# A change to a kernel

A Trainium2 kernel in raw Bass. Each change is traced through the code before it is run; then its result is given, and at the end why.

## The inputs

From the reference program:

~~~python
D_MODEL = 2048
BATCH = 1
SEQ = 256
DEPTH = 1
MIX_WIDTH = D_MODEL
POOL_WIDTH = MIX_WIDTH // 2
POOL_WINDOWS = (2, 4, 8, 16)
POOL_GROUP = POOL_WIDTH // len(POOL_WINDOWS)
ATTN_WIDTH = MIX_WIDTH - POOL_WIDTH
HEAD_DIM = 128
N_HEADS = ATTN_WIDTH // HEAD_DIM
DILATED_PATTERNS = ((128, 1), (512, 4), (2048, 16))
MAX_WINDOW = max(w for w, _ in DILATED_PATTERNS)
Q_BLOCK = 128
IN_WIDTH = POOL_WIDTH + 3 * ATTN_WIDTH
D_FF = 4 * D_MODEL
NORM_EPS = 1e-6
N_BRANCH = 4
BRANCH_WIDTH = 512
EPS = 1e-6
N_MOD = 6
DA_HEADS = 4
DA_QK_DIM = 64
DA_V_DIM = 128
N_BUCKETS = 32
MAX_DISTANCE = 128
ML_HEADS = 4
ML_DIM = 128
ML_CONV = 4
GLA_HEADS = 4
GLA_DK = 64
GLA_DV = 128
GLA_RANK = 16
GLA_TAU = 16.0
CHUNK = 64
S5_CH = 16
S5_GROUPS = BRANCH_WIDTH // S5_CH
S5_STATE = 64
FFN_HIDDEN = -(-(8 * D_MODEL) // (3 * 256)) * 256
DA_QK_W = DA_HEADS * 2 * DA_QK_DIM
DA_V_W = DA_HEADS * DA_V_DIM
ML_W = ML_HEADS * ML_DIM
GLA_K_W = GLA_HEADS * GLA_DK
GLA_V_W = GLA_HEADS * GLA_DV
def setup_inputs(seed=0):
    out = dict(first_inputs(seed))
    for name, value in second_inputs(seed + 1).items():
        if name != "x":
            out[name + "_2"] = value
    return out
def setup_inputs(seed=0):
    import zlib
    import numpy as np
    out = dict(_drawn_inputs(seed))
    spreads = {}
    factors = {'ada_b_2': 3.315,
     'norm_g_2': 7.569,
     'gla_ba_2': 6.012,
     's5_a_re_2': 64.0,
     's5_a_im_2': 64.0,
     's5_log_dt_2': 64.0,
     's5_b_re_2': 64.0,
     's5_b_im_2': 64.0,
     's5_c_re_2': 64.0,
     's5_c_im_2': 64.0,
     's5_glu_b_2': 64.0,
     'b_gate_2': 36.443,
     'rel_bias_2': 7.784}
    for name, (base, spread) in spreads.items():
        noise = np.random.default_rng([zlib.crc32(name.encode()), seed]).standard_normal(out[name].shape)
        drawn = base * np.exp(spread * noise) if base else spread * noise
        out[name] = __import__('jax').numpy.asarray(drawn.astype(out[name].dtype))
    for name, factor in factors.items():
        out[name] = (out[name] * factor).astype(out[name].dtype)
    return out
~~~

## The kernel

This version passes the check below. Parts that the changes do not touch are left out, as marked.

~~~python
from contextlib import ExitStack
import numpy as np
import concourse.bass as bass
from concourse import mybir
F32 = mybir.dt.float32
F32R = mybir.dt.float32r
ALU = mybir.AluOpType
ACT = mybir.ActivationFunctionType
AX_X = mybir.AxisListType.X
P = 128
S = 256
D = 2048
KT = D // P
# ... lines 14 to 16 left out
UK = 2
COLS = 512
FT = COLS // P
RAW = 4
LEAD = 4
UA = KT // UK
UB = FT // UK
D_FF = 4 * D
FFN = 5632
# ... lines 26 to 32 stand in the diff
UG = UA // 2
OUT_ORDER = [(c, UG * half + q) for c, half in OUT_GROUPS for q in ((2, 3, 0, 1) if (c, half) == (0, 0) else range(UG))]
OUT_LAST = [UG * OUT_GROUPS.index((c, 1)) + UG - 1 for c in range(4)]
R_END_H = H_FFN + 3 * FFN_SUPER
POOL_WINDOWS = (2, 4, 8, 16)
POOL_PAD = max(POOL_WINDOWS)
# ... lines 39 to 46 stand in the diff
    POOL_BUFS[_g] = [(_next + i) % 2 for i in range(POOL_WINDOWS[_g].bit_length() - 1)]
    _next = 1 - POOL_BUFS[_g][-1]
POOL_END = {50: 2, 53: 3, 57: 0, 58: 1}
SCORES_AT = (25, 28, 31, 34, 41, 44, 47, 50)
# ... lines 51 to 55 left out
LAM_INIT = 0.8 - 0.6 * float(np.exp(-0.3 * 0))
# ... lines 57 to 75 left out
ADA_RING = 4
# ... lines 77 to 97 left out
WIDE_K, WIDE_COLS = 2 * UK, COLS // 2
IN2_SLOT = {}
_slot = 0
# ... lines 101 to 127 left out
X_PIECES = ((0, 2), (2, 4), (4, 8), (8, 16))
# ... lines 129 to 143 left out
def s5_in_blocks(inputs):
    blocks = np.zeros((S5_TILES, 8, S5_CH, 2, 4, 2, S5_STATE), np.float32)
    for part, n in enumerate(("s5_b_re_2", "s5_b_im_2")):
        b = np.reshape(inputs[n], (S5_TILES, 4, 2, S5_STATE, S5_CH))
# ... lines 148 to 150 left out
    return blocks.reshape(S5_TILES, P, 2 * 4 * P)
def small_columns(inputs):
    w = np.reshape(inputs["w_in_2"], (SMALL_UNITS, SMALL_K, P, -1)).transpose(0, 2, 1, 3)
    o = np.zeros((SMALL_UNITS, P, SMALL_K, P), np.float32)
    for at, col, n in ((0, COL_GATES, BR_HEADS), (32, COL_GATES + BR_HEADS, BR_HEADS), (64, COL_GLA_A, GLA_RANK)):
        o[:, :, :, at:at + n] = w[:, :, :, col:col + n]
    return o
def wide_columns(inputs):
# ... lines 159 to 164 stand in the diff
    p = np.arange(P)[:, None]
    for qt, (at, keys) in enumerate(((0, P), (P, S))):
        d = qt * P + p - np.arange(keys)[None, :]
        n = np.zeros(d.shape)
# ... lines 169 to 171 left out
        c["dist"][:, at:at + keys] = np.where(n > 0, -d, NEG)
    j, t = np.arange(P)[:, None], np.arange(P)[None, :]
    for i, level in enumerate(GLA_LEVELS):
        c["levels"][:, i * P:(i + 1) * P] = ((t // level) % 2 == 1) & (j // level == t // level - 1)
    c["causal"][:] = np.where(j >= t, 0.0, NEG)
    for g, w in enumerate(POOL_WINDOWS):
        c["poolfix"][:, g * POOL_PAD:(g + 1) * POOL_PAD] = w / np.minimum(np.arange(POOL_PAD) + 1, w)
# ... lines 179 to 185 left out
    large = exact + (np.log(np.maximum(n, 1) / exact) / np.log(MAX_DISTANCE / exact) * (N_BUCKETS - exact)).astype(int)
    bucket = np.where(n < exact, n, np.minimum(large, N_BUCKETS - 1))
# ... lines 188 to 192 left out
    return np.concatenate([c[n] for n in CONST], axis=1)
SEMS = """first_in first_hi const_in gain_turned gain_ready vec_in tokens_in small_in x_turned cs_ready lam_sums exps_ready
bias_psum bias_copied bias_in hi_ready lo_ready unit_done drained0 drained1 sq_ready sq_summed sum_ready
var_ready std_ready hop_hi hop_ready tok_sums tok_var tok_guess half_done inv_psum xT_ready gain_rows wide_in mix_read
pool_w_in pool_summed pooled pool_psum pool_ready a_scores a_masked a_negmax a_exp a_probs a_probsT_psum a_probsT
a_out_psum a_out hid_sq hid_turned hid_hi hid_ready ada_used mod_summed mod_ready gates_ready d_scores
d_masked d_negmax d_exp d_probs d_probsT_psum d_probsT d_out_psum d_out branch_ready hn_sq hn_sum
hn_var hn_std m_conv m_silu m_absz m_log m_rows m_bc m_BT m_qk m_A m_E m_S m_ST_psum m_ST m_out_psum
# ... lines 201 to 208 stand in the diff
    sem = {n: ctx.enter_context(nc.semaphore(n)) for n in SEMS}
    x_in = [ctx.enter_context(nc.semaphore(f"x_in{i}")) for i in range(4)]
    raw_landed = [ctx.enter_context(nc.semaphore(f"raw_landed{i}")) for i in range(RAW)]
    ada_landed = [ctx.enter_context(nc.semaphore(f"ada_landed{i}")) for i in range(ADA_RING)]
    drained = [sem["drained0"], sem["drained1"]]
# ... lines 214 to 216 left out
    hop = sb("hop_part", [P, KT, 2, S], F32R)
    hop_hi, hop_lo = hop[:, :, 0], hop[:, :, 1]
    hid_hi = sb("hid_hi_part", [P, 2, FT, S], F32R)
    hid_lo = sb("hid_lo_part", [P, 2, FT, S], F32R)
    w_raw = sb("w_raw", [P, RAW, UK, COLS])
    w_hi = sb("w_hi", [P, LEAD, UK, COLS], F32R)
    w_lo = sb("w_lo", [P, LEAD, UK, COLS], F32R)
# ... lines 224 to 257 left out
    SETS = [(PS[0], PS[1]), (PS[2], PS[3])]
# ... lines 259 to 264 left out
    def T(t, n=None):
        return arena[:, t, :] if n is None else arena[:, t:t + n, :]
    def flat(ap):
        return ap.rearrange("p a b -> p (a b)")
# ... lines 269 to 318 left out
    SUM_X, SUM_MLP, SUM_MID, SUM_Y, SUM_MIX, SUM_FFN, SUM_POOL, SUM_HEADS = range(8)
    SUM_BRANCH = {1: SUM_POOL, 2: SUM_HEADS}
    def inverse(i, t):
        return tok_inv[:, TT * i + t:TT * i + t + 1]
    def units(w):
        return w.rearrange("(q k p) n -> q p k n", p=P, k=UK)
    w_in, w_out, w_up, w_down = (units(a[n][0]) for n in ("w_in", "w_out", "w_up", "w_down"))
# ... lines 326 to 335 left out
    def _(sp):
        def load_x(i):
            k0, k1 = X_PIECES[i]
            sp.dma_start(T(XT + k0, k1 - k0), x_by_dim[:, k0:k1]).then_inc(x_in[i], 16)
# ... lines 340 to 342 left out
        def load(R, j, src, cond=True):
            if cond:
                sp.wait_ge(sem["lo_ready"], R * 8 + (j - RAW + 1))
            sp.dma_start(w_raw[:, j % RAW], src).then_inc(raw_landed[j % RAW], 16)
        def load_gate_rows(g):
            sp.wait_ge(sem["gate_bias"], g + 1)
            sp.dma_start(gate_raw, a["b_gate_2"][0][g // 4, part(g % 4)].partition_broadcast(P)).then_inc(sem["gate_rows_in"], 16)
# ... lines 350 to 361 left out
        sp.dma_start(vecs[:, 0:KT], columns[:, 0:KT]).then_inc(sem["vec_in"], 16)
        first = slice(IN_ORDER[0] * COLS, (IN_ORDER[0] + 1) * COLS)
        sp.dma_start(w_raw[:, 0, 0], w_in[0, :, 0, first]).then_inc(sem["first_in"], 16)
        sp.dma_start(w_raw[:, 0, 1], w_in[0, :, 1, first]).then_inc(raw_landed[0], 16)
        load_x(1)
        for q in range(1, RAW):
            load(0, q, w_in[q, :, :, first], cond=False)
            if q < 3:
                load_x(q + 1)
        sp.dma_start(vecs[:, KT:], columns[:, KT:]).then_inc(sem["tokens_in"], 16)
        for g in range(2):
            for j in range(4 * UA):
                if g == 0 and j < RAW:
# ... lines 375 to 381 stand in the diff
                    sp.dma_start(const[:], consts).then_inc(sem["const_in"], 16)
        for j in range(4 * UA):
            ada(ADA_OUT, j, G_OUT, ada_cols(G_OUT))
            c, q = OUT_ORDER[j]
            load(R_OUT, j, w_out[q, :, :, c * COLS:(c + 1) * COLS])
        for q in range(UA):
            load(R_MLP, q, w_up[q, :, :, 0:COLS])
# ... lines 389 to 409 left out
        def load_small(q):
            sp.wait_ge(sem["lo_ready"], in2_before(3, q))
            for k in range(0, SMALL_K, UK):
                sp.dma_start(small(w_raw, q)[:, k:k + UK], small_in[q, :, k:k + UK]).then_inc(raw_landed[q], 16)
        for c, q in IN2_UNITS:
# ... lines 415 to 419 left out
            else:
                col = in2_col(c)
                if (c, q) >= (4, 0):
                    sp.wait_ge(sem["lo_ready"], in2_before(c, q))
# ... lines 424 to 468 left out
    def _(pe):
        def mm(o, w, r, start=True, stop=True):
            return nc.tensor.matmul(o, w, r, start=start, stop=stop, skip_group_check=True)
        def unit(R, j, s, hi, lo, k0, first, last, ftiles=FT):
            pe.wait_ge(sem["lo_ready"], R * 8 + (j + 1))
            slot = j % LEAD
# ... lines 475 to 481 left out
            m.then_inc(sem["unit_done"], 1)
        def early_unit(j, s, last):
            def place(f):
                return SETS[s][f // 2][:, (f % 2) * S:(f % 2 + 1) * S], slice(f * P, (f + 1) * P)
            slot = j % LEAD
# ... lines 487 to 494 left out
            pe.wait_ge(sem["hi_ready"], R_IN * 8 + (j + 1))
            for k in range(1 if j == 0 else 0, UK):
                high(k)
            pe.wait_ge(sem["lo_ready"], R_IN * 8 + (j + 1))
# ... lines 499 to 502 left out
            m.then_inc(sem["unit_done"], 1)
        def token_unit(R, j, s, hi, lo, k0, first, last):
            pe.wait_ge(sem["lo_ready"], R * 8 + (j + 1))
            slot = j % LEAD
# ... lines 507 to 512 left out
            m.then_inc(sem["unit_done"], 1)
        def token_half(j, s, t, hi, lo, k0, first, last, keep=0):
            o, rows = SETS[s][t][:], slice(t * P, (t + 1) * P)
            wh, wl = (held(b, j) for b in (hid_hi, hid_lo)) if j < keep else (b[:, j % LEAD] for b in (w_hi, w_lo))
# ... lines 517 to 521 left out
        def chunk(R, j0, H, s, hi=hop_hi, lo=hop_lo, nu=UA, ftiles=FT, ready=None, between=None):
# ... lines 523 to 529 left out
        def token_chunk(R, j0, H, s, hi=hop_hi, lo=hop_lo, nu=UA, ready=None, between=None):
            pe.wait_ge(drained[s], H + 1)
            for q in range(nu):
                if ready:
                    ready(q)
                token_unit(R, j0 + q, s, hi, lo, UK * q, q == 0, q == nu - 1)
                if between:
                    between(j0 + q)
        def wide_chunk(c, between):
            for q in range(UA):
                i, k0 = IN2_SLOT[c] + q // (UA // 2), WIDE_K * q % KT
                if q % (UA // 2) == 0:
                    pe.wait_ge(drained[i % 2], H_IN2 + i // 2 + 1)
                pe.wait_ge(sem["lo_ready"], in2_done(c, q))
                wh, wl = (flat(w[:, q % LEAD]).rearrange("p (k n) -> p k n", k=WIDE_K) for w in (w_hi, w_lo))
                tiles = [(SETS[i % 2][f], k, slice(f * P, (f + 1) * P)) for f in range(2) for k in range(WIDE_K)]
                for o, k, cols in tiles:
                    mm(o[:], wh[:, k, cols], flat(hop[:, k0 + k]), start=k0 + k == 0, stop=False)
                for o, k, cols in tiles:
# ... lines 549 to 554 stand in the diff
                pe.wait_ge(sem["var_ready"], n - 1)
            for t in range(TT):
                m = mm(PS[4][:, t:t + 1], T(BRANCH_SQ[n])[:, t * P:(t + 1) * P], ones[:, 0:1])
            m.then_inc(sem["sum_ready"], 1)
        def normed(n):
            return lambda q: pe.wait_ge(sem["hop_ready"], HOP[n] + UK * (q + 1))
# ... lines 561 to 574 left out
        def scores(o, q, k):
            mm(o[:, 0:P], q[:, 0:P], k[:, 0:P])
            return mm(o[:, P:CW], q[:, P:S], k[:, 0:S])
# ... lines 578 to 581 left out
        def weighted_values(o, v, pt):
            mm(o[:, 0:S], v[:, 0:P], pt[:, 0:S], stop=False)
            return mm(o[:, P:S], v[:, P:S], pt[:, S:CW], start=False)
        def turn_pair(o, src):
# ... lines 586 to 592 stand in the diff
            for g, bank in zip(groups, banks):
                pe.wait_ge(sem["pooled"], POOL_ORDER.index(g) + 1)
                for f in range(2):
                    for c in range(2):
                        m = mm(PS[bank][:, f * S:(f + 1) * S], pool_w[:, 2 * g + c, f * P:(f + 1) * P], T(2 * g + c),
                               start=c == 0 and f == 0, stop=c == 1)
                m.then_inc(sem["pool_psum"], 1)
        def first_mixer(u):
            if u == 14:
                pe.wait_ge(sem["inverse_ready"], 1)
                for t in range(TT):
                    m = mm(PS[4][:, t * P:(t + 1) * P], ones[:], span(46, t * P, P))
                m.then_inc(sem["inv_psum"], 1)
            if u == 17:
                pe.wait_ge(drained[0], H_IN + 2)
                pe.wait_ge(sem["const_in"], 16)
                pe.wait_ge(sem["small_in"], 16 * N_SMALL)
                mm(PS[4][0:BR_HEADS, 0:384], bias_table, C("rowsel", n=384)[BROWS, :]).then_inc(sem["bias_psum"], 1)
# ... lines 611 to 635 left out
                pool_product(POOL_ORDER[2:4], (6, 7))
        pe.wait_ge(drained[0], H_IN + 1)
        for q in range(UA):
            normed(0)(q)
# ... lines 640 to 646 stand in the diff
                if i == 0:
                    stored(7)
                for h in range(2):
                    g = 2 * i + h
# ... lines 651 to 654 left out
            for c in range(3):
                if u == OUT_LAST[c] + (3 if c == 0 else 2):
                    i = OUT_GROUPS.index((c, 1))
# ... lines 658 to 671 left out
        def down(R, j0, H, s0, par, ready, between=None):
# ... lines 673 to 676 left out
        def last_rows(q):
            if q == 3:
                pe.wait_ge(drained[1], H_MLP + 1)
# ... lines 680 to 687 left out
        token_chunk(R_MLP, 0, H_MLP, 0, ready=last_rows)
        with pe.Fori(0, MLP_SUPER // 2 - 1) as i:
            R, H = R_MLP + 1 + 4 * i, H_MLP + 5 * i
# ... lines 691 to 694 left out
        R, H = R_MLP + 29, H_MLP + 35
        token_chunk(R, 0, H, 1)
        down(R, 8, H + 1, 0, 0, MLP_SUPER - 1, between=turn_at(11, MLP_SUPER - 1))
        def turn_half(n, t, src):
            pe.wait_ge(sem["rows_ready"], ROW_SETS[n] + t + 1)
# ... lines 700 to 706 left out
        def turn_rest(n, c, src):
            pe.wait_ge(sem["rows_ready"], ROW_SETS[n] + c + 1)
            pe.wait_ge(sem["xT_ready"], KEPT[n] + STAGGER + 2 * (c - 1))
            turn_chunk(n, c, src, ((4, 5), (6, 7))[c % 2])
        def staggered_chunk(n, R, H, src, between=None):
            pe.wait_ge(drained[0], H + 1)
            for t in range(TT):
                for q in range(STAGGER):
                    if t == 0:
                        if q == 3:
                            turn_half(n, 1, src)
                        pe.wait_ge(sem["lo_ready"], R * 8 + (q + 1))
# ... lines 719 to 722 left out
                    if t == 1:
                        m.then_inc(sem["unit_done"], 1)
            for q in range(STAGGER, UA):
                pe.wait_ge(sem["hop_ready"], HOP[n] + UK * (q + 1))
# ... lines 727 to 730 left out
        def tiled_down(R, j0, H, hi, lo, before_last=None):
            for t in range(TT):
                for q in range(STAGGER):
                    n, k = 2 + q // UB, q % UB
                    if t == 0:
                        if k == 0:
                            pe.wait_ge(drained[n % 2], H + 1)
                        pe.wait_ge(sem["lo_ready"], R * 8 + (j0 + q + 1))
# ... lines 739 to 741 left out
                    if t == 1:
                        m.then_inc(sem["unit_done"], 1)
# ... lines 744 to 756 left out
        pe.wait_ge(drained[1], H_IN2 + IN2_SLOT[3] // 2 + 1)
        for q in range(SMALL_UNITS):
            pe.wait_ge(sem["lo_ready"], in2_done(3, q))
# ... lines 760 to 765 left out
            m.then_inc(sem["unit_done"], 2)
        def attention_steps(h):
            def steps(u):
                q = u % UA
                if q == 0:
                    for c in range(2):
                        pe.wait_ge(drained[c], H_IN2 + 4 - c)
# ... lines 773 to 847 left out
        def gla_steps(u):
            if u % 4 == 2 and u // 4 < GLA_STEPS:
# ... lines 850 to 855 left out
                q0, k0 = (28, 30) if level == 0 else (44, 46)
# ... lines 857 to 908 left out
        def s5_steps(g):
            for t in range(S5_TILES):
                slot = S5_SLOT[t]
# ... lines 912 to 939 left out
                pe.wait_ge(sem["merged_kept"], n)
# ... lines 941 to 945 left out
            m.then_inc(sem["merged_turned"], 1)
        for i in range(4):
            R, H = R_GATE + 5 * i, H_GATE + 4 * i
# ... lines 949 to 952 left out
                pe.wait_ge(sem["gate_bias"], g + 2)
# ... lines 954 to 968 left out
        for q in range(UA - STAGGER, UA):
            pe.wait_ge(sem["lo_ready"], R_OUT2 * 8 + (3 * UA + q + 1))
            m = token_half(3 * UA + q, 1, 0, hop_hi, hop_lo, UK * q, False, q == UA - 1)
        m.then_inc(sem["half_done"], 1)
        for q in range(UA - STAGGER, UA):
            m = token_half(3 * UA + q, 1, 1, hop_hi, hop_lo, UK * q, False, q == UA - 1)
            m.then_inc(sem["unit_done"], 1)
# ... lines 976 to 979 left out
        def ffn_step(R, H, at, par, m, between=None):
# ... lines 981 to 987 left out
        R, H = R_FFN + 2 + 6 * PAIRS, H_FFN + 1 + 6 * PAIRS
# ... lines 989 to 1003 left out
    def _(act):
        def copy(o, i, scale=1.0):
            return nc.scalar.activation(o, i, ACT.Copy, scale=scale)
        def split(R, j, first=False, cols=COLS):
            act.wait_ge(raw_landed[j % RAW], (R * (8 // RAW) + j // RAW) * 16 + 16)
            if not first:
                act.wait_ge(sem["unit_done"], R * 8 + (j - LEAD + 1))
            copy(w_hi[:, j % LEAD, :, 0:cols], w_raw[:, j % RAW, :, 0:cols]).then_inc(sem["hi_ready"], 1)
# ... lines 1012 to 1014 left out
        def halves(ap):
            return ap.rearrange("p (a b) -> p a b", a=2)
# ... lines 1017 to 1022 left out
        def branch_hi(first, n, name):
            for k in range(first, first + n):
                copy(hop_hi[:, k], T(k), scale=vec(name, k % BRANCH_TILES)).then_inc(sem["hop_hi"], 1)
# ... lines 1026 to 1048 left out
        def then(ins):
            chained[0] += 1
            ins.then_inc(sem["act_chain"], 1)
            act.wait_ge(sem["act_chain"], chained[0])
        def inverse_root(o, v):
            return nc.scalar.activation(o, v, ACT.Abs_reciprocal_sqrt)
        def hi_pair(n, b):
            act.wait_ge(sem["xT_ready"], TURNED[n] + b // 2 + 1)
            copy(hop_hi[:, 2 * b:2 * b + 2], T(XT + 2 * b, 2)).then_inc(sem["hop_hi"], 2)
        DT, MAG, THR, SIN, HALF = 0, 1, 2, 3, 4
        act.wait_ge(sem["cleared"], 1)
        copy(tok_guess[:, 0:1], ones[:, 0:1])
        act.wait_ge(sem["vec_in"], 16)
        for b in range(KT // 2):
# ... lines 1063 to 1067 left out
            m.then_inc(sem["hop_hi"], 2)
            if b == 0:
                act.wait_ge(sem["first_in"], 16)
                copy(w_hi[:, 0, 0], w_raw[:, 0, 0]).then_inc(sem["first_hi"], 1)
                act.wait_ge(raw_landed[0], 16)
                act.wait_ge(sem["first_hi"], 1)
                copy(w_hi[:, 0, 1], w_raw[:, 0, 1]).then_inc(sem["hi_ready"], 1)
            else:
                split(R_IN, b, first=b < LEAD)
        def first_mixer(u):
# ... lines 1078 to 1114 left out
            for i, first in enumerate((0, 2)):
                if u == (57, 59)[i]:
                    for g, bank in zip(POOL_ORDER[first:first + 2], ((4, 5), (6, 7))[i]):
                        act.wait_ge(sem["pool_psum"], POOL_ORDER.index(g) + 1)
# ... lines 1119 to 1122 left out
            if u == 60:
                act.wait_ge(sem["pool_ready"], 4)
                branch_hi(4, 4, "pool_out_norm_g")
                branch_hi(0, 4, "pool_out_norm_g")
# ... lines 1127 to 1135 stand in the diff
            if j == 0:
                act.wait_ge(sem["a_out"], HEADS // 2)
                branch_hi(8, 4, "attn_out_norm_g")
                squares(2, 0, 8)
            if j in (2, 3):
                act.wait_ge(sem["a_out_psum"], HEADS // 2 + j - 1)
                copy(T(8 + 2 * j, 2), halves(PS[(7, 5)[j - 2]][:])).then_inc(sem["a_out"], 1)
# ... lines 1143 to 1158 left out
            if 0 <= b < 6:
                act.wait_ge(sem["unit_done"], R_OUT * 8 + 3 * UA + b + 1)
# ... lines 1161 to 1184 left out
        for j in range(UA):
            split(R_MLP, j + LEAD)
            if j == 0:
                act.wait_ge(drained[1], H_MLP + 1)
# ... lines 1189 to 1195 left out
        act.wait_ge(sem["inverse_ready"], 2)
# ... lines 1197 to 1213 left out
        def both_squares():
            act.wait_ge(drained[0], H_IN2)
            act.wait_ge(sem["s_spilled"], 16 * S5_TILES)
            token_square(SUM_MID, 0, x_tok, 16)
            act.wait_ge(sem["half_gained"], 1)
            return token_square(SUM_Y, 0, Y_TOK, 20)
        def half_square(n, t, spare):
            k = 2 * t + n - 2
            cols = part(n)
            act.wait_ge(sem["half_added"], k + 1)
            nc.scalar.activation(span(spare, 0, COLS), x_tok[:, t, cols], ACT.Square, accum_out=sums[:, SUM_MID, t, n:n + 1])
            act.wait_ge(sem["half_gained"], 2 + k + 1)
# ... lines 1226 to 1231 left out
        def hi_half(n, t, b):
            cols = slice(t * P, (t + 1) * P)
            act.wait_ge(sem["xT_ready"], KEPT[n] + STAGGER * t + b + 1)
            copy(hop_hi[:, 2 * b:2 * b + 2, cols], T(XT + 2 * b, 2)[:, :, cols]).then_inc(sem["hop_hi"], 1)
# ... lines 1236 to 1243 left out
        def hi_rest(n, b):
            act.wait_ge(sem["xT_ready"], KEPT[n] + 2 * STAGGER + b - 4 + 1)
            copy(hop_hi[:, 2 * b:2 * b + 2], T(XT + 2 * b, 2)).then_inc(sem["hop_hi"], 2)
# ... lines 1247 to 1266 left out
        act.wait_ge(drained[1], H_IN2)
        token_square(SUM_MID, 1, x_tok, 24)
        held_split(R_IN2, 0)
        act.wait_ge(sem["half_gained"], 2)
# ... lines 1271 to 1290 left out
        def projection_unit(c, q):
            ahead = in2_ahead(c, q)
            slot = ahead[1] % LEAD
            at = UA * ahead[0] + ahead[1] + (UA - LEAD if ahead[0] == 3 else 0)
            act.wait_ge(raw_landed[slot], (R_IN2 * (8 // RAW) + at // RAW) * 16 + 16)
            act.wait_ge(sem["unit_done"], in2_before(*ahead))
# ... lines 1297 to 1300 left out
        def wide_lo(c, q):
            if c not in WIDE or q % (UA // 2) != UA // 2 - 1:
                return
            half_chunk = q // (UA // 2)
            act.wait_ge(sem["unit_done"], in2_done(c, q))
            for f in range(2):
                m = copy(T(IN2_TILE[c] + 2 * half_chunk + f), SETS[(IN2_SLOT[c] + half_chunk) % 2][f][:, S:2 * S])
            m.then_inc(sem["wide_lo"], 1)
# ... lines 1309 to 1360 left out
            act.wait_ge(sem["gate_rows_in"], 16 * (g + 1))
            for t in range(TT):
                m = copy(SETS[0][t][:], gate_raw)
            m.then_inc(sem["gate_bias"], 1)
# ... lines 1365 to 1441 left out
        def s5_steps(g):
            for t in range(1, S5_TILES):
                slot = S5_SLOT[t - 1]
# ... lines 1445 to 1489 left out
                    act.wait_ge(sem["merged_turned"], n + 1)
# ... lines 1491 to 1493 left out
                    m.then_inc(sem["merged_kept"], 1)
                b = j - 31
                if i == 3 and 0 <= b < 6:
                    act.wait_ge(sem["unit_done"], (R_GATE + 15) * 8 + 30 + b + 1)
                    act.wait_ge(sem["merged_kept"], b // 2 + 1)
# ... lines 1499 to 1509 left out
                act.wait_ge(sem["merged_turned"], 4)
# ... lines 1511 to 1529 left out
        act.wait_ge(sem["unit_done"], R_FFN * 8)
# ... lines 1531 to 1593 left out
            act.wait_ge(sem["half_added"], 4 + 2 * t + n - 2 + 1)
# ... lines 1595 to 1601 left out
    def _(dve):
        V = nc.vector
        steps = [0]
        def then(ins):
            steps[0] += 1
            ins.then_inc(sem["dve_chain"], 1)
            dve.wait_ge(sem["dve_chain"], steps[0])
        def stt(o, i0, scalar, i1, op0, op1, **k):
            return V.scalar_tensor_tensor(o, i0, scalar, i1, op0, op1, **k)
        def split(R, j, cols=COLS):
            dve.wait_ge(sem["hi_ready"], R * 8 + (j + 1))
            V.tensor_tensor(w_lo[:, j % LEAD, :, 0:cols], w_raw[:, j % RAW, :, 0:cols],
                            w_hi[:, j % LEAD, :, 0:cols].bitcast(F32), ALU.subtract).then_inc(sem["lo_ready"], 1)
        def held_split(R, j):
            dve.wait_ge(sem["hi_ready"], R * 8 + (j + 1))
            V.tensor_tensor(held(hid_lo, j), w_raw[:, j % RAW], held(hid_hi, j).bitcast(F32), ALU.subtract).then_inc(sem["lo_ready"], 1)
        def halves(ap):
            return ap.rearrange("p (a b) -> p a b", a=2)
        def add_tokens(R, j, s, at, c):
            dve.wait_ge(sem["unit_done"], R * 8 + (j + 1))
# ... lines 1622 to 1628 left out
        def token_variance(k, i, sig, count):
# ... lines 1630 to 1632 left out
            V.tensor_scalar(v, v, 1.0 / D, EPS, ALU.mult, ALU.add).then_inc(sem["tok_var"], 1)
# ... lines 1634 to 1637 left out
        def branch_lo(first, n, name):
            for k in range(first, first + n):
                i = HOP[1] + (k + BRANCH_TILES // 2) % BRANCH_TILES if k < BRANCH_TILES else HOP[2] + k - BRANCH_TILES
                dve.wait_ge(sem["hop_hi"], i + 1)
# ... lines 1642 to 1650 left out
        def add_branch(i):
            c, half = OUT_GROUPS[i]
            dve.wait_ge(sem["unit_done"], R_OUT * 8 + UG * (i + 1))
# ... lines 1654 to 1657 left out
        def lo_pair(n, b):
            dve.wait_ge(sem["hop_hi"], HOP[n] + 2 * (b + 1))
# ... lines 1660 to 1664 left out
        V.memset(bias_all[:], 1.0).then_inc(sem["dve_chain"], 1)
        steps[0] += 1
        dve.wait_ge(sem["dve_chain"], 1)
        dve.sem_inc(drained[0], 1)
        dve.sem_inc(drained[1], 1)
        dve.sem_inc(sem["cleared"], 1)
        def by_token(ap, tiles):
            return ap.unsqueeze(1).to_broadcast([P, tiles, S])
        for b in range(KT // 2):
            dve.wait_ge(sem["hop_hi"], 2 * (b + 1))
# ... lines 1675 to 1678 left out
        def lambda_sums():
            dve.wait_ge(sem["small_in"], 16 * N_SMALL)
# ... lines 1681 to 1687 left out
        def ada(slots, j, g):
            for i, u in enumerate(slots):
                if u == j:
                    k = i % KT
                    slot = k % ADA_RING
                    acc = span(ADA_ACC, 0, ADA_COLS)
                    w = span(ADA_SLOTS, slot * ADA_COLS, ADA_COLS)
                    dve.wait_ge(ada_landed[slot], ((g + i // KT) * (KT // ADA_RING) + (k // ADA_RING + 1)) * 16)
# ... lines 1696 to 1724 left out
        def first_mixer(u):
# ... lines 1726 to 1748 left out
        def pool_end(g):
            dve.wait_ge(sem["pool_summed"], POOL_ORDER.index(g) + 1)
            u, total = T(2 * g, 2), pool_bufs[POOL_BUFS[g][-1]]
            scale = C("poolfix", lo=g * POOL_PAD, n=POOL_PAD).unsqueeze(1).to_broadcast([P, 2, POOL_PAD])
# ... lines 1753 to 1768 stand in the diff
            return s5v[:, i]
        def s5_angle():
            dve.wait_ge(sem["exps_ready"], 1)
            then(V.tensor_tensor(v(MAG), v(DT), are, ALU.mult))
            then(V.tensor_tensor(v(THR), v(DT), aim, ALU.mult))
            then(V.tensor_scalar(v(K), v(THR), float(1 / (2 * np.pi)), ROUND, ALU.mult, ALU.add))
# ... lines 1775 to 1820 left out
        inv0 = T(45)
        for j in range(8 * UA):
            if j == 14:
                dve.wait_ge(sem["inv_psum"], 1)
                then(V.tensor_copy(inv0, PS[4][:, 0:S]))
                scaled_chunk(0)
            if j == 63:
# ... lines 1828 to 1835 stand in the diff
                dve.sem_inc(sem["s_pow"], 1)
            if j == 11:
                token_variance(1, SUM_X, sem["tok_sums"], 1)
            if j == 12:
                token_inverse(1, SUM_X)
                dve.wait_ge(sem["const_in"], 16)
                for t in range(TT):
                    m = V.tensor_scalar(span(46, t * P, P), ident, inverse(SUM_X, t), None, ALU.mult)
                m.then_inc(sem["inverse_ready"], 1)
# ... lines 1845 to 1889 left out
        for j in range(UA):
# ... lines 1891 to 1896 left out
            if j == 5:
                token_inverse(2, SUM_MLP)
                dve.sem_inc(sem["inverse_ready"], 1)
        def turn_blocks(m):
            dve.wait_ge(sem["hid_sq"], m + 1)
            V.transpose(flat(T(HID_B, FT)), flat(T(0, FT))).then_inc(sem["hid_turned"], 1)
# ... lines 1903 to 1906 left out
        with dve.Fori(0, MLP_SUPER // 2 - 1) as i:
            R, H = R_MLP + 1 + 4 * i, H_MLP + 5 * i
# ... lines 1909 to 1939 left out
        def lo_half(n, t, b):
            cols = slice(t * P, (t + 1) * P)
            dve.wait_ge(sem["hop_hi"], HOP[n] + STAGGER * t + b + 1)
            V.tensor_tensor(hop_lo[:, 2 * b:2 * b + 2, cols], T(XT + 2 * b, 2)[:, :, cols],
                            hop_hi[:, 2 * b:2 * b + 2, cols].bitcast(F32), ALU.subtract).then_inc(sem["hop_ready"], 1)
        def gained(t, n):
            return V.tensor_tensor(Y_TOK[:, t, part(n)], x_tok[:, t, part(n)], wide[:, part(n)], ALU.mult)
        for j in range(3 * UA - LEAD):
# ... lines 1948 to 1958 left out
            if j in (17, 19):
                n = j // 19
                dve.wait_ge(drained[n], H_IN2)
                for t in range(TT):
                    m = gained(t, n)
                m.then_inc(sem["half_gained"], 1)
        def last_part(n, t):
# ... lines 1966 to 1968 left out
            else:
                dve.wait_ge(sem["unit_done"], (R_MLP + 29) * 8 + 20 + UB * (n - 1))
            V.tensor_tensor(x_tok[:, t, part(n)], SETS[n % 2][t][:], x_tok[:, t, part(n)], ALU.add).then_inc(sem["half_added"], 1)
            dve.wait_ge(sem["half_added"], k + 1)
            gained(t, n).then_inc(sem["half_gained"], 1)
            if t == 1:
                dve.sem_inc(drained[n % 2], 1)
# ... lines 1976 to 1994 left out
        mid_scaled(0, half(0)).then_inc(sem["rows_ready"], 1)
# ... lines 1996 to 2006 left out
        mid_scaled(1, half(0)).then_inc(sem["rows_ready"], 1)
# ... lines 2008 to 2013 left out
        mid_scaled(1, part(2)).then_inc(sem["rows_ready"], 1)
# ... lines 2015 to 2018 left out
        mid_scaled(1, part(3)).then_inc(sem["rows_ready"], 1)
        def projection_unit(c, q):
            ahead = in2_ahead(c, q)
            slot = ahead[1] % LEAD
# ... lines 2023 to 2025 left out
                                ALU.subtract).then_inc(sem["lo_ready"], 2)
            else:
                V.tensor_tensor(w_lo[:, slot], w_raw[:, slot], w_hi[:, slot].bitcast(F32), ALU.subtract).then_inc(sem["lo_ready"], 1)
        def wide_store(c, q):
            if c not in WIDE or q % (UA // 2) != UA // 2 - 1:
                return
            half_chunk = q // (UA // 2)
            s = (IN2_SLOT[c] + half_chunk) % 2
            dve.wait_ge(sem["wide_lo"], 2 * WIDE.index(c) + half_chunk + 1)
# ... lines 2035 to 2157 left out
                    dve.sem_inc(sem["gate_bias"], 1)
# ... lines 2159 to 2304 left out
        for i in range(4):
            R, H = R_GATE + 5 * i, H_GATE + 4 * i
# ... lines 2307 to 2319 left out
                    dve.wait_ge(sem["unit_done"], R * 8 + (j + 1))
# ... lines 2321 to 2388 left out
        scaled(0, half(0)).then_inc(sem["rows_ready"], 1)
# ... lines 2390 to 2403 left out
        row_variance(NEXT_COL[1], SUM_X, 1, 2).then_inc(sem["tok_var"], 1)
        row_inverse(8, NEXT_COL[1])
        scaled(1, half(0)).then_inc(sem["rows_ready"], 1)
# ... lines 2407 to 2411 left out
        scaled(1, part(2)).then_inc(sem["rows_ready"], 1)
# ... lines 2413 to 2416 left out
        scaled(1, part(3)).then_inc(sem["rows_ready"], 1)
# ... lines 2418 to 2438 left out
        dve.wait_ge(sem["cleared"], 2)
        dve.wait_ge(sem["unit_done"], R_FFN * 8 + 2 * UA)
        product(H_FFN)
        PAIRS = FFN_SUPER // 2 - 1
        with dve.Fori(0, PAIRS) as i:
            R, H = R_FFN + 2 + 6 * i, H_FFN + 1 + 6 * i
            for j in range(48):
# ... lines 2446 to 2452 left out
                if j % 24 == 15:
                    dve.wait_ge(sem["unit_done"], R * 8 + (j + 1))
# ... lines 2455 to 2457 left out
        for j in range(48):
# ... lines 2459 to 2465 left out
            if j % 24 == 15:
                dve.wait_ge(sem["unit_done"], R * 8 + (j + 1))
# ... lines 2468 to 2494 left out
        def final_part(n, t):
# ... lines 2496 to 2498 left out
            else:
                dve.wait_ge(sem["unit_done"], R * 8 + LEAD + UB * (n - 1))
            V.tensor_tensor(ACC_TOK[:, t, part(n)], SETS[n % 2][t][:], ACC_TOK[:, t, part(n)], ALU.add).then_inc(sem["half_added"], 1)
            dve.wait_ge(sem["half_added"], 4 + k + 1)
# ... lines 2503 to 2506 left out
        cols = [TT * SUM_FFN + t for t in range(TT)]
# ... lines 2508 to 2525 left out
    def _(pool):
        G = nc.gpsimd
        steps = [0]
        def then(ins):
            steps[0] += 1
            ins.then_inc(sem["pool_chain"], 1)
            pool.wait_ge(sem["pool_chain"], steps[0])
        def small(o, i):
            pool.dma_start(o, i).then_inc(sem["small_in"], 16)
        pool.wait_ge(sem["cleared"], 1)
        pool.wait_ge(sem["lo_ready"], 12)
# ... lines 2537 to 2542 left out
        for o in s5c:
            small(flat(o[:]), s5_in[:, at:at + 256])
            at += 256
        small(s5v[:, 15, :], s5_in[:, at:at + 16])
        pool.wait_ge(sem["bias_copied"], 1)
        pool.dma_start(bias_row_scratch[:], span(32, 0, 384)[0:BR_HEADS, :]).then_inc(sem["scratch_out"], 16)
        pool.wait_ge(sem["scratch_out"], 16)
        pool.dma_start(T(32, 8), a["pool_w"][0].rearrange("g (c p) f -> p (g c) f", p=P)).then_inc(sem["pool_w_in"], 16)
        pad = POOL_PAD
        for b in pool_bufs:
# ... lines 2553 to 2560 stand in the diff
            m = G.tensor_tensor(sums_of[0][:, :, pad + 1:], u[:, :, 1:], u[:, :, 0:S - 1], ALU.add)
            for n, (src, dst) in enumerate(zip(sums_of, sums_of[1:])):
                lag = 2 << n
                then(m)
                if n == 0 and POOL_ORDER.index(g) > 0:
                    pool.wait_ge(sem["pooled"], POOL_ORDER.index(g))
                m = G.tensor_tensor(dst[:, :, pad:], src[:, :, pad:], src[:, :, pad - lag:pad + S - lag], ALU.add)
            m.then_inc(sem["pool_summed"], 1)
            h = POOL_ORDER.index(g)
            pool.dma_start(bias_scratch[h], bass.AP(bias_row_scratch, h * 384, [[0, P], [1, 384]])).then_inc(sem["scratch_out"], 16)
            pool.wait_ge(sem["pool_summed"], POOL_ORDER.index(g) + 1)
# ... lines 2572 to 2597 left out
        for t in range(S5_TILES):
# ... lines 2599 to 2612 left out
            pool.dma_start(s5_scratch[t], flat(T(16, 12))).then_inc(sem["s_spilled"], 16)
        pool.wait_ge(sem["hop_ready"], HOP[7])
        pool.wait_ge(sem["x_normed"], 4)
        pool.wait_ge(sem["scratch_out"], 80)
# ... lines 2617 to 2621 left out
        def gain_out(i):
            pool.wait_ge(sem["gain_rows"], i + 1)
            pool.dma_start(gain_scratch[i].rearrange("(k p) -> k p", p=P),
                           gain_rows[32 + 32 * i:32 + 32 * i + KT, :]).then_inc(sem["scratch_out"], 16)
            pool.wait_ge(sem["scratch_out"], 16 * i + 96)
        gain_out(0)
        pool.wait_ge(sem["mod_ready"], G_IN2 + 1)
        for i in range(2):
            for j in (IN2_SLOT[4 + i], IN2_SLOT[4 + i] + 1):
                pool.wait_ge(drained[j % 2], H_IN2 + j // 2 + 2)
# ... lines 2632 to 2641 left out
        pool.sem_inc(sem["m_conv"], 1)
        pool.wait_ge(sem["x_normed"], 4)
        pool.dma_start(x_scratch[:], x[:]).then_inc(sem["x_parked"], 16)
        def tables_back(t):
            pool.dma_start(T((58, 16)[t % 2], 8), s5_scratch[t, :, 0:8 * S].rearrange("p (k n) -> p k n", k=8)
                           ).then_inc(s_in[t % 2], 16)
            pool.dma_start(T(S5_B[t % 2], 4), s5_blocks[t].rearrange("p (k n) -> p k n", k=4)).then_inc(s_in[t % 2], 16)
# ... lines 2649 to 2669 left out
        G.memset(T(0, KT), 0.0).then_inc(sem["cleared"], 1)
# ... lines 2671 to 2676 left out
ffn_w_in_2 ffn_w_out_2""".split()
def kernel(**inputs):
# ... lines 2679 to 2682 left out
    for name in INPUTS:
        v = np.ascontiguousarray(inputs[name])
        arrays[f"in_{name}"] = v
        aps[name] = nc.dram_tensor(f"in_{name}", v.shape, mybir.dt.from_np(v.dtype), kind="ExternalInput").ap()
    arrays["in_constants"] = shape_constants()
    consts = nc.dram_tensor("in_constants", arrays["in_constants"].shape, F32, kind="ExternalInput").ap()
    by_dim = np.ascontiguousarray(arrays["in_x"].reshape(S, KT, P).transpose(2, 1, 0))
# ... lines 2690 to 2700 stand in the diff
~~~

## The check

Each version is built for the chip and then run in the instruction-level simulator with its race detector on. The run must end, and the outputs must be finite and agree with the reference within bounds. A version can fail by a data race, a semaphore race, a deadlock, NaN or inf, wrong values, a read of memory that it has not written, or a refusal by the build. The simulator fills memory that was never written with NaN and refuses most reads of bytes that still belong to an earlier tile.

## Change 1, to the kernel above

~~~diff
--- before.py
+++ after.py
@@ -26,7 +26,7 @@
 MLP_SUPER = D_FF // COLS
 FFN_SUPER = FFN // COLS
 R_IN, R_OUT, R_MLP, R_IN2, R_GATE, R_OUT2, R_FFN = 0, 8, 12, 44, 56, 76, 80
-H_IN, H_OUT, H_MLP, H_IN2, H_GATE, H_OUT2, H_FFN = 0, 4, 8, 48, 58, 74, 76
+H_IN, H_OUT, H_MLP, H_IN2, H_GATE, H_OUT2, H_FFN = 0, 7, 11, 51, 61, 77, 79
 def out_evicted(i):
     return H_OUT + i // 2 + 2
 OUT_GROUPS = [(0, 0), (1, 0), (0, 1), (1, 1), (2, 0), (2, 1), (3, 0), (3, 1)]
@@ -39,8 +39,17 @@
 HEADS = 8
 DILATED_PATTERNS = ((128, 1), (512, 4), (2048, 16))
 A_SCALE = float(P) ** -0.5
-IN_ORDER = (2, 4, 6, 3, 5, 1, 0, 7)
+IN_ORDER = (2, 6, 4, 3, 5, 1, 0, 7)
 POOL_ORDER = (2, 3, 0, 1)
+IN_WIDE = (2, 3, 4, 5, 6)
+IN_SLOT = {}
+_slot = 0
+for _p in range(8):
+    IN_SLOT[_p] = _slot
+    _slot += 2 if _p in IN_WIDE else 1
+IN_END = [IN_SLOT[_p] + (1 if _p in IN_WIDE else 0) for _p in range(8)]
+def in_drained(slot):
+    return H_IN + slot // 2 + 2
 POOL_BUFS = {}
 _next = 1
 for _g in POOL_ORDER:
@@ -159,6 +168,11 @@
     w = np.reshape(inputs["w_in_2"], (D, -1))
     cols = [w[:, in2_col(c):in2_col(c) + COLS].reshape(UA // 2, WIDE_K, P, 2, WIDE_COLS).transpose(3, 0, 2, 1, 4) for c in WIDE]
     return np.stack(cols).reshape(len(WIDE), UA, P, UK, COLS)
+def wide_first_columns(inputs):
+    w = np.reshape(inputs["w_in"], (D, -1))
+    cols = [w[:, IN_ORDER[p] * COLS:(IN_ORDER[p] + 1) * COLS].reshape(UA // 2, WIDE_K, P, 2, WIDE_COLS).transpose(3, 0, 2, 1, 4)
+            for p in IN_WIDE]
+    return np.stack(cols).reshape(len(IN_WIDE), UA, P, UK, COLS)
 def shape_constants():
     c = {n: np.zeros((P, w), np.float32) for n, (_, w) in CONST.items()}
     c["ident"][:] = np.eye(P)
@@ -201,8 +215,8 @@
 m_out m_sig g_z_psum g_z g_absz g_log g_arg g_exp g_qk g_att_psum g_att_read g_att g_x_copied
 g_out_psum g_out g_sig s_trig s_sin s_pow s_spilled s_in0 s_in1 s_c0 s_c1 s_bu_psum s_bu s_first s_x
 s_y_psum s_y s_z s_glu_psum s_glu glu_in x_normed x_parked x_back op_hi sig_free merged_hi merged_ready res_ready stored
-wide_lo gate_rows_in gate_bias merged_turned merged_kept half_added half_gained act_chain dve_chain pool_chain scratch_out rows_ready inverse_ready cleared""".split()
-def two_blocks(nc, a, consts, columns, x_by_dim, s5_in, s5_blocks, small_in, wide_in2, out):
+wide_lo gate_rows_in gate_bias in_lo merged_turned merged_kept half_added half_gained act_chain dve_chain pool_chain scratch_out rows_ready inverse_ready cleared""".split()
+def two_blocks(nc, a, consts, columns, x_by_dim, s5_in, s5_blocks, small_in, wide_in1, wide_in2, out):
     ctx = ExitStack()
     def sb(name, shape, dt=F32):
         return ctx.enter_context(nc.sbuf_tensor(name, shape, dt))
@@ -375,7 +389,8 @@
                     continue
                 ada(ADA_FIRST, 4 * UA * g + j, G_IN, ada_cols(G_IN))
                 c = IN_ORDER[4 * g + j // UA]
-                load(R_IN + 4 * g, j, w_in[j % UA, :, :, c * COLS:(c + 1) * COLS])
+                p = 4 * g + j // UA
+                load(R_IN + 4 * g, j, wide_in1[IN_WIDE.index(p), j % UA] if p in IN_WIDE else w_in[j % UA, :, :, c * COLS:(c + 1) * COLS])
                 if g == 0 and 5 <= j < 9:
                     load_tokens(j - 5)
                 if (g, j) == (0, 9):
@@ -549,6 +564,20 @@
                     m = mm(o[:, 0:S], wl[:, k, cols], hop_hi[:, k0 + k], start=False, stop=k0 + k == KT - 1)
                 m.then_inc(sem["unit_done"], 1)
                 between(UA * c + q)
+        def wide_first(p, between):
+            for q in range(UA):
+                i, k0 = IN_SLOT[p] + q // (UA // 2), WIDE_K * q % KT
+                if q % (UA // 2) == 0:
+                    pe.wait_ge(drained[i % 2], in_drained(i) - 1)
+                pe.wait_ge(sem["lo_ready"], R_IN * 8 + UA * p + q + 1)
+                wh, wl = (flat(w[:, q % LEAD]).rearrange("p (k n) -> p k n", k=WIDE_K) for w in (w_hi, w_lo))
+                for f in range(2):
+                    o, cols = SETS[i % 2][f], slice(f * P, (f + 1) * P)
+                    for k in range(WIDE_K):
+                        mm(o[:], wh[:, k, cols], flat(hop[:, k0 + k]), start=k0 + k == 0, stop=False)
+                        m = mm(o[:, 0:S], wl[:, k, cols], hop_hi[:, k0 + k], start=False, stop=k0 + k == KT - 1)
+                m.then_inc(sem["unit_done"], 1)
+                between(UA * p + q)
         def branch_sum(n):
             pe.wait_ge(sem["sq_summed"], n)
             if n > 1:
@@ -586,7 +615,7 @@
             nc.tensor.transpose(o[:, 0:P], src[:, 0:P], ident)
             return nc.tensor.transpose(o[:, P:S], src[:, P:S], ident)
         def stored(p):
-            pe.wait_ge(drained[p % 2], H_IN + p // 2 + 2)
+            pe.wait_ge(drained[IN_END[p] % 2], in_drained(IN_END[p]))
         def pool_product(groups, banks):
             pool_w = T(32, 8)
             pe.wait_ge(sem["pool_w_in"], 16)
@@ -640,7 +669,10 @@
             early_unit(q, 0, q == UA - 1)
             first_mixer(q)
         for p in range(1, 8):
-            (token_chunk if IN_ORDER[p] >= 6 else chunk)(R_IN, UA * p, H_IN + p // 2, p % 2, between=first_mixer)
+            if p in IN_WIDE:
+                wide_first(p, first_mixer)
+            else:
+                token_chunk(R_IN, UA * p, H_IN + IN_SLOT[p] // 2, IN_SLOT[p] % 2, between=first_mixer)
         def last_heads(u):
             if u in (2, 3):
                 i = u - 2
@@ -1127,9 +1159,19 @@
             if u == 62:
                 for g in range(2):
                     squares(1, g, 0)
+        def first_lo(j):
+            p, q = j // UA, j % UA
+            if p not in IN_WIDE or q % (UA // 2) != UA // 2 - 1:
+                return
+            half_chunk = q // (UA // 2)
+            act.wait_ge(sem["unit_done"], R_IN * 8 + j + 1)
+            for f in range(2):
+                m = copy(T(4 * IN_ORDER[p] + 2 * half_chunk + f), SETS[(IN_SLOT[p] + half_chunk) % 2][f][:, S:2 * S])
+            m.then_inc(sem["in_lo"], 1)
         for j in range(8 * UA):
             if j >= LEAD:
                 split(R_IN, j + LEAD)
+            first_lo(j)
             first_mixer(j)
         for j in range(4 * UA):
             split(R_OUT, j + LEAD)
@@ -1753,16 +1795,25 @@
             then(V.tensor_tensor(total[:, :, POOL_PAD:2 * POOL_PAD], total[:, :, POOL_PAD:2 * POOL_PAD], scale, ALU.mult))
             stt(u, total[:, :, POOL_PAD:], 1.0 / POOL_WINDOWS[g], u, ALU.mult, ALU.subtract).then_inc(sem["pooled"], 1)
         def scaled_chunk(p):
+            s = IN_SLOT[p] % 2
             dve.wait_ge(sem["unit_done"], R_IN * 8 + UA * (p + 1))
             if IN_ORDER[p] >= 6:
                 for t in range(TT):
                     m = V.tensor_scalar(T(4 * IN_ORDER[p], 4)[:, :, t * P:(t + 1) * P],
-                                        SETS[p % 2][t][:].rearrange("p (h d) -> p h d", h=4), inverse(SUM_X, t), None, ALU.mult)
-                m.then_inc(drained[p % 2], 1)
+                                        SETS[s][t][:].rearrange("p (h d) -> p h d", h=4), inverse(SUM_X, t), None, ALU.mult)
+                m.then_inc(drained[s], 1)
                 return
             for b in range(2):
-                m = V.tensor_tensor(T(4 * IN_ORDER[p] + 2 * b, 2), halves(SETS[p % 2][b][:]), by_token(inv0, 2), ALU.mult)
-            m.then_inc(drained[p % 2], 1)
+                m = V.tensor_tensor(T(4 * IN_ORDER[p] + 2 * b, 2), halves(SETS[s][b][:]), by_token(inv0, 2), ALU.mult)
+            m.then_inc(drained[s], 1)
+        def scaled_half(p, half_chunk):
+            s = (IN_SLOT[p] + half_chunk) % 2
+            o = T(4 * IN_ORDER[p] + 2 * half_chunk, 2)
+            dve.wait_ge(sem["in_lo"], 2 * IN_WIDE.index(p) + half_chunk + 1)
+            for f in range(2):
+                m = V.tensor_tensor(o[:, f], SETS[s][f][:, 0:S], o[:, f], ALU.add)
+            then(m)
+            V.tensor_tensor(o, o, by_token(inv0, 2), ALU.mult).then_inc(drained[s], 1)
         DT, MAG, THR, SIN, HALF, COS, RE, IM, DEN, FRE, FIM, T0, T1, K = range(14)
         are, aim = vec("s5_a_re_2", 0, 16), vec("s5_a_im_2", 0, 16)
         def v(i):
@@ -1828,8 +1879,12 @@
                 scaled_chunk(7)
             if j >= LEAD:
                 split(R_IN, j + LEAD)
-            if j % UA == UA - 1 and 0 < j // UA < 7:
-                scaled_chunk(j // UA)
+            if j // UA in IN_WIDE and j % (UA // 2) == UA // 2 - 1:
+                scaled_half(j // UA, j % UA // (UA // 2))
+            if j == UA * IN_WIDE[-1] + UA - 1:
+                dve.sem_inc(drained[1], 1)
+            if j == 2 * UA - 1:
+                scaled_chunk(1)
             if j in coefficients:
                 coefficients[j]()
             if j == 40:
@@ -2553,8 +2608,8 @@
             then(G.memset(b, 0.0))
         for g in POOL_ORDER:
             w = POOL_WINDOWS[g]
-            p = IN_ORDER.index(g // 2)
-            pool.wait_ge(drained[p % 2], H_IN + p // 2 + 2)
+            slot = IN_SLOT[IN_ORDER.index(g // 2)] + g % 2
+            pool.wait_ge(drained[slot % 2], in_drained(slot))
             u = T(2 * g, 2)
             sums_of = [pool_bufs[i] for i in POOL_BUFS[g]]
             G.tensor_copy(sums_of[0][:, :, pad:pad + 1], u[:, :, 0:1])
@@ -2690,11 +2745,11 @@
     laid_out = {}
     for name, v in (("in_columns", vector_columns(inputs)), ("in_x_by_dim", by_dim), ("in_s5", s5_columns(inputs)),
                     ("in_s5_blocks", s5_in_blocks(inputs)), ("in_small_columns", small_columns(inputs)),
-                    ("in_wide_columns", wide_columns(inputs))):
+                    ("in_wide_first", wide_first_columns(inputs)), ("in_wide_columns", wide_columns(inputs))):
         arrays[name] = np.ascontiguousarray(v)
         laid_out[name] = nc.dram_tensor(name, v.shape, F32, kind="ExternalInput").ap()
     out = nc.dram_tensor("out_0", (1, S, D), F32, kind="ExternalOutput").ap()
     two_blocks(nc, aps, consts, laid_out["in_columns"], laid_out["in_x_by_dim"], laid_out["in_s5"],
-               laid_out["in_s5_blocks"], laid_out["in_small_columns"], laid_out["in_wide_columns"], out)
+               laid_out["in_s5_blocks"], laid_out["in_small_columns"], laid_out["in_wide_first"], laid_out["in_wide_columns"], out)
     r = run_bass_kernel_spmd(nc, [arrays], core_ids=[0])
     return r.results[0]["out_0"]
~~~

### Trace

1. Hunks, in order.
 - The `H_*` bases after `H_IN` rise by 3.
 - `IN_ORDER` swaps columns 4 and 6. `IN_WIDE`, `IN_SLOT`, `IN_END` and `in_drained` are new.
 - `wide_first_columns` is a new host layout. A semaphore `in_lo` and a parameter `wide_in1` are added.
 - SP loads `w_raw` from `wide_in1` for wide positions.
 - PE gains `wide_first`. `stored` and the position loop use slots.
 - ACT gains `first_lo` (PSUM columns 256..511 into arena tiles).
 - DVE: `scaled_chunk` uses slot parity, `scaled_half` is new, and the loop gains a bare `dve.sem_inc(drained[1], 1)`.
 - Pool waits by slot. The host passes the new array.

2. Slots. Widths are 1,1,2,2,2,2,2,1, so `IN_SLOT` = 0,1,2,4,6,8,10,12 and `IN_END` = 0,1,3,5,7,9,11,12. Even slots 0,2,..,12 number seven and odd slots 1,..,11 number six. With the initial increment, `drained[0]` ends at 8 and `drained[1]` at 7. The bare increment lifts `drained[1]` to 8, which is `H_OUT + 1` with `H_OUT = 7`. The other bases move by the same 3, so the totals agree.

3. Weight layout. For a position, (D, 512) becomes [4, 4, P, 2, 256], is transposed to [2, 4, P, 4, 256] and reshaped to (8, P, 2, 512). Unit q holds column half q//4 and K tiles 4(q%4)..+3. `wide_first` uses `k0 = WIDE_K * q % KT`: q=0 gives 0, q=3 gives 12, q=4 gives 0, q=7 gives 12. It flattens `w_hi[:, q % LEAD]` to k=4, n=256. The two views match. The source tile [P, 2, 512] matches `w_raw[:, j % RAW]`.

4. Arithmetic in PSUM. `flat(hop[:, k0 + k])` is hi then lo, 512 columns, one full bank. The first matmul of each bank has start=True at `k0+k==0` and sets the whole bank; the later low-weight matmuls add into `o[:, 0:S]`. Each `SETS[i % 2][f]` is its own bank, so no second group clears it. Columns 0..255 hold wh·hi + wl·hi, columns 256..511 wh·lo, and their sum is what `scaled_half` forms. All of `hop` was awaited by PE during position 0 through `normed(0)(q)`.

5. Does PE reuse a bank too early? Slot 2 waits `drained[0] >= in_drained(2)-1 = 2`, given by slot 0. Slot 3 waits `drained[1] >= 2`, given by `scaled_chunk(1)` at j=15. Slot 11 waits `drained[1] >= 6`, given by slot 9. Position 7 waits `drained[0] >= H_IN+6+1 = 7`, given by slot 10. These waits close bank reuse.

6. Could the three engines wait in a circle? At j=19 ACT has already run `split(R_IN, 23)`, which waits for unit_done 20; `first_lo(19)` asks for the same 20. DVE's `split(23)` needs that hi_ready, and then `scaled_half(2, 0)` needs `in_lo >= 1`. PE reaches unit 24 before it needs slot 2 drained (`drained[0] >= 3`). The last half, j=55, needs `in_lo >= 10`, and `first_lo` fires twice for each of five positions. No cycle.

7. Operands in `scaled_half`. Each add takes one PSUM and one SBUF input, which the Trainium skill permits for VectorE. ACT's copy into `o` is awaited by `in_lo`; `then(m)` waits before the in-place multiply. `inv0` is written at j=14, before the first use at j=19. Whether an earlier reader of the target arena tiles is still active when ACT writes depends on lines left out.

8. PE's attention steps. Column 4 is now at position 2 and column 6 at position 1. The `stored(...)` arguments in `first_mixer` are left out, so whether the score step at 25 waits for the right position cannot be settled.

9. Pool. g=2: position 5, slot 8, `drained[0] >= 6`, supplied by slots 0,2,4,6,8. g=3: slot 9, `drained[1] >= 6`, supplied by slots 1,3,5,7,9. g=0: slot 10, `drained[0] >= 7`. g=1: slot 11, `drained[1] >= in_drained(11) = 5+2 = 7`, after which it reads `u = T(2, 2)`.

10. Is the seventh increment of `drained[1]` unique? At j=55 DVE runs `scaled_half(6, 1)`, with s = 11 % 2 = 1, ending in `V.tensor_tensor(o, o, by_token(inv0, 2), ALU.mult).then_inc(drained[s], 1)`, with `o = T(2, 2)`. The next statement is `if j == UA * IN_WIDE[-1] + UA - 1: dve.sem_inc(drained[1], 1)`, also at 55. Nothing stands between them: `split` ran before `scaled_half`, and `then(m)` waits for the adds, not the multiply.

11. Does program order save it? The Trainium skill's PSUM page says that the sequencer waits only for prior engine instructions to be dispatched, so a semaphore step after a compute instruction is no completion signal. `drained[1]` stands at 6 after slot 9. The bare increment can bring it to 7 while the multiply still reads and writes T(2, 2), and the multiply then brings it to 8.

12. Who is met by the wrong one? Pool's g=1 wait for 7 can be satisfied by either increment. PE's wait for 8 needs both and is safe. An earlier wait may delay Pool in time: g=1 comes after g=0's steps. Does any of them order Pool after the multiply? For g=0, the waits are on `drained[0]` and on `pool_summed`, its own. `pooled` for g=0 comes at `POOL_END` 57, later than j=55, but the printed wait `pool.wait_ge(sem["pooled"], POOL_ORDER.index(g))` for g=1 stands after the first add of `u`, and so after the read. Lines 2572 onward are left out. By the printed lines the wait of 7 is what admits the read.

13. Compare the other bare increments. The initial two `drained` increments follow `dve.wait_ge(sem["dve_chain"], 1)`, and the one in `last_part` follows a wait on `half_added`, which covers the PSUM read. The new one has no wait in front of it that covers the multiply, which itself increments `drained[1]`.

14. Weighing. Counts, layouts, banks and the ACT to DVE handoff hold. The fault found is the unordered pair of increments on `drained[1]` at j=55: Pool's wait for 7 can be met by the bare one. The exposed read of T(2, 2) is the data-race side of the same fault, but it rests on the ambiguous semaphore. The forecast is a semaphore race; what remains for a pass is that the checker takes both increments, coming from one engine, as ordered.

Verdict before the run: it fails with a semaphore race (chance of passing: 33 in 100).

### Result

The version failed with a semaphore race.

~~~text
SemaphoreRace: Pool (I-17701) waits for semaphore $119 drained1 >= 7, which can be met by DVE (I-14406) (incremented it to 7) and also by DVE (I-14407) (incremented it to 8): on hardware the wait may pass after either.
~~~

## Trying a fix

Steps 10 and 11 found this fault: I-14406 and I-14407 are the two `drained[1]` increments at j=55, to 7 and 8, and Pool's wait is that of g=1. The repair tried here keeps both counts but makes the bare increment follow the multiply's completion.

~~~diff
--- before.py
+++ after.py
@@ -1883,4 +1883,5 @@
                 scaled_half(j // UA, j % UA // (UA // 2))
             if j == UA * IN_WIDE[-1] + UA - 1:
+                dve.wait_ge(drained[1], in_drained(IN_END[IN_WIDE[-1]]))
                 dve.sem_inc(drained[1], 1)
             if j == 2 * UA - 1:
~~~

The new wait is for `in_drained(11)` = 7. With six counts after slot 9, only the multiply of slot 11 can supply the seventh, so the bare increment is always the eighth and Pool's wait has one meaning. Totals stay at 8, and DVE waits only for its own issued work, so no circle forms. The remaining risk is a second fault in left-out lines, chiefly the `stored` arguments after columns 4 and 6 swapped. Chance of passing: 70 in 100.

The patched version passed the check.

The run confirms that the wait on 7 clears the semaphore race and that the counts still agree; the patched version was not run on a chip. It cures the fault: the wait holds the step to 8 until the multiply is complete. DVE's later instructions are held back by the same wait. The feared fault in the left-out `stored` arguments did not appear.

## Why change 1 failed

For a wait for at least a count, a further increment is safe when it is ordered after the wait, or after the increments that the wait counted; the bare one was neither. Before the change no bare increment of `drained` stood in this stretch: eight positions gave each parity four, each attached to the compute instruction that ended its chunk.

A chip could be harmed (not run): the Trainium skill's PSUM page says sequencer instructions, semaphore operations among them, wait only for earlier instructions to be dispatched. Pool could therefore read `T(2, 2)` before the multiply lands, unless a wait in the left-out lines of its earlier steps holds it back.

The trace in hindsight. The forecast was right, by the right cause. Steps 10 to 12 decided it, and they hold. Step 7's "first use at j=19" of `inv0` holds for `scaled_half` only: `scaled_chunk(0)` already reads `inv0` at j = 14, after the `then` on its copy, so the order is still safe. Recounted: `drained[0]` 1 + 7 = 8, `drained[1]` 1 + 6 + 1 = 8, slot 11 needs 6, the last half needs `in_lo` 10. Steps 7, 8 and 12 rested partly on left-out lines, and step 14 kept a guess that the checker might take one engine's increments as ordered; the message settles that guess for a bare increment behind a compute instruction. The early read of `T(2, 2)` in step 14 is closed in the patched version; its pass leaves no failure from steps 7 and 8 in the simulator.

To carry over. When a change adds a semaphore increment, check for every wait for a lower count that the new increment is ordered after that wait, or after the increments that the wait counts. A bare increment behind a compute instruction is not ordered after that instruction's own increment unless a wait that covers it or an explicit drain stands between them.
